# A change to a kernel

A Trainium2 kernel in Tile. Each change is traced through the code before it is run; then its result is given, and at the end why.

## The inputs

From the reference program:

~~~python
D_MODEL = 2048
BATCH = 1
SEQ = 256
DEPTH = 1
N_MIXERS = 2
GRID_W = 64
N_HEADS = 16
HEAD_DIM = D_MODEL // N_HEADS
WIN_H_MAX = 8
WIN_W = 16
CONV_WIDTH = 31
D_FF = 4 * D_MODEL
N_CONV_LAYERS = (DEPTH + N_MIXERS - 1) // N_MIXERS
N_NA_LAYERS = DEPTH // N_MIXERS
NORM_EPS = 1e-5
CHUNK = 64
HEAD_DIM_2 = 128
N_HEADS_SB = 8
N_HEADS_FOX = 8
W_SB = N_HEADS_SB * HEAD_DIM_2
W_FOX = N_HEADS_FOX * HEAD_DIM_2
MIX_WIDTH = W_SB + W_FOX
IN_COLS = 3 * W_SB + 3 * W_FOX + N_HEADS_FOX
D_FF_2 = 4 * D_MODEL
Q_BLOCK = 128
EPS = 1e-6
_drawn_inputs = setup_inputs
def setup_inputs(seed=0):
    out = dict(first_inputs(seed))
    for name, value in second_inputs(seed + 1).items():
        if name != "x":
            out[name + "_2"] = value
    return out
def setup_inputs(seed=0):
    import zlib
    import numpy as np
    out = dict(_drawn_inputs(seed))
    spreads = {}
    factors = {'norm_mix_g': 3.879,
     'norm_ffn_g': 2.925,
     'conv_b_pw1': 3.34,
     'conv_ln_g': 3.372,
     'conv_ln_b': 3.562,
     'conv_b_dw': 5.631,
     'conv_b_pw2': 5.415}
    for name, (base, spread) in spreads.items():
        noise = np.random.default_rng([zlib.crc32(name.encode()), seed]).standard_normal(out[name].shape)
        drawn = base * np.exp(spread * noise) if base else spread * noise
        out[name] = __import__('jax').numpy.asarray(drawn.astype(out[name].dtype))
    for name, factor in factors.items():
        out[name] = (out[name] * factor).astype(out[name].dtype)
    return out
~~~

## The kernel

This version passes the check below.

~~~python
from contextlib import ExitStack
import concourse.bass as bass
import concourse.tile as tile
from concourse import mybir
from concourse._compat import with_exitstack
from concourse.masks import make_identity
F32 = mybir.dt.float32
F32R = mybir.dt.float32r
AF = mybir.ActivationFunctionType
ALU = mybir.AluOpType
AX = mybir.AxisListType
PSUM = bass.MemoryType.PSUM
P = 128
T = 256
D = 2048
FF = 8192
KT = 31
PAD = 15
NB = 16
HD = 128
EPS1 = 1e-5
EPS2 = 1e-6
NEG = -3.0e38
N_PE = 4
N_PE_LAST = (10, 15)
LOADS = 3
SPLITS = 2
@with_exitstack
def kernel_body(
    ctx, tc, x, norm_mix_g, norm_ffn_g, final_norm_g, w_pw1, b_pw1, w_dw, b_dw,
    ln_g, ln_b, w_pw2, b_pw2, ffn_up, ffn_down, g_attn, w_in, b_f, g_out_sb,
    g_out_fox, w_out, g_mlp, w_up2, w_down2, g_final, out,
):
    nc = tc.nc
    x, out = x[0], out[0]
    norm_mix_g, norm_ffn_g, g_attn, g_mlp = (a[0] for a in (norm_mix_g, norm_ffn_g, g_attn, g_mlp))
    w_pw1, b_pw1, w_dw, b_dw, ln_g, ln_b, w_pw2, b_pw2 = (
        a[0] for a in (w_pw1, b_pw1, w_dw, b_dw, ln_g, ln_b, w_pw2, b_pw2))
    ffn_up, ffn_down, w_in, w_out, w_up2, w_down2 = (
        a[0] for a in (ffn_up, ffn_down, w_in, w_out, w_up2, w_down2))
    g_out_sb, g_out_fox = g_out_sb[0], g_out_fox[0]
    const = ctx.enter_context(tc.tile_pool(name="const", bufs=1))
    wpool = ctx.enter_context(tc.tile_pool(name="wpool", bufs=3))
    xpool = ctx.enter_context(tc.tile_pool(name="xpool", bufs=7))
    work = ctx.enter_context(tc.tile_pool(name="work", bufs=6))
    small = ctx.enter_context(tc.tile_pool(name="small", bufs=2))
    psum = ctx.enter_context(tc.tile_pool(name="psum", bufs=2, space=PSUM))
    def ps2(shape, name):
        return psum.tile(shape, F32, tag="ps2", name=name, bufs=2)
    def ps1(shape, name):
        return psum.tile(shape, F32, tag="ps1", name=name, bufs=4)
    def wk(shape, name):
        return work.tile(shape, F32, tag="wk", name=name)
    def xt_tile(name):
        return xpool.tile([P, 4, 2, T], F32R, tag="xt", name=name)
    state = {}
    ident = const.tile([P, P], F32, name="ident")
    ones = const.tile([P, P], F32, name="ones")
    ones_c = const.tile([P, P], F32, name="ones_c")
    fmask = const.tile([P, 3, P], F32, name="fmask")
    smask = const.tile([P, 3, P], F32, name="smask")
    tri = const.tile([P, P], F32, name="tri")
    col = const.tile([P, 4], F32, name="col")
    vt = const.tile([P, 176], F32, name="vt")
    wd = const.tile([P, NB, 32], F32, name="wd")
    bf16c = const.tile([16, 1], F32, name="bf16c")
    gcomb = const.tile([P, NB], F32, name="gcomb")
    res = const.tile([P, 2, D], F32, name="res")
    one_c, eps1_c, eps2_c, zero_c = (col[:, i:i + 1] for i in range(4))
    G_MIX, G_FFN, G_ATTN, G_MLP, G_FIN, B_DW, LN_G, LN_B = (16 * i for i in range(8))
    B_PW1, G_SB, G_FOX = 128, 160, 168
    def vcol(base, i):
        return vt[:, base + i:base + i + 1]
    def bcast_rows(v, name):
        t = xpool.tile([P, D], F32, tag="xt", name=name)
        nc.scalar.dma_start(out=t, in_=bass.AP(tensor=v.tensor, offset=v.offset, ap=[[0, P], [1, D]]))
        return t
    steps = []
    def unit_std(w, r0, c0):
        return ([(4, 512, 0, w[r0:r0 + 512, c0:c0 + 512])], "v")
    raws, parts = {}, {}
    def load(i):
        srcs, lo = steps[i][0]
        raw = wpool.tile([P, D], F32, tag="raw", name=f"raw{i}")
        for k, width, off, ap in srcs:
            dst = raw.rearrange("p (k c) -> p k c", k=k)
            n = ap.shape[1]
            nc.sync.dma_start(out=dst[:, :, off:off + n], in_=ap.rearrange("(k p) c -> p k c", p=P))
        raws[i] = raw
    def split(i):
        srcs, eng = steps[i][0]
        raw = raws.pop(i)
        hi = wpool.tile([P, D], F32R, tag="hi", name=f"hi{i}")
        lo = wpool.tile([P, D], F32R, tag="lo", name=f"lo{i}")
        nc.scalar.copy(hi, raw)
        e = nc.gpsimd if eng == "p" else nc.vector
        e.tensor_tensor(out=lo, in0=raw, in1=hi.bitcast(F32), op=ALU.subtract)
        k = srcs[0][0]
        parts[i] = (hi.rearrange("p (k c) -> p k c", k=k), lo.rearrange("p (k c) -> p k c", k=k))
    pending = []
    def defer(n, fn):
        pending.append([n, fn])
    def step(unit, fn):
        steps.append((unit, fn))
    def run_pending():
        for e in pending:
            e[0] -= 1
        while True:
            for j, e in enumerate(pending):
                if e[0] <= 0:
                    pending.pop(j)
                    e[1]()
                    break
            else:
                return
    def emit_all():
        nl = ns = 0
        for i, (unit, fn) in enumerate(steps):
            while nl < min(len(steps), i + LOADS + SPLITS):
                load(nl)
                nl += 1
                if ns < nl - LOADS:
                    split(ns)
                    ns += 1
            while ns < min(len(steps), i + SPLITS + 1):
                split(ns)
                ns += 1
            hi, lo = parts.pop(i)
            fn(hi, lo)
            run_pending()
        while pending:
            run_pending()
    mm = nc.tensor.matmul
    def split_act(src, hi, lo):
        nc.scalar.copy(hi, src)
        nc.vector.tensor_tensor(out=lo, in0=src, in1=hi.bitcast(F32), op=ALU.subtract)
    def transpose_chunk(src, h, c, gain, dst):
        pt = ps1([P, 4, P], f"pt{h}{c}")
        for k in range(4):
            nc.tensor.transpose(pt[:, k, :], src[:, k * P:(k + 1) * P], ident)
        xf = wk([P, 4, P], "xf")
        g = gain[:, 4 * c:4 * c + 4].unsqueeze(2).to_broadcast([P, 4, P])
        nc.vector.tensor_tensor(out=xf, in0=pt, in1=g, op=ALU.mult)
        split_act(xf, dst[:, :, 0, h * P:(h + 1) * P], dst[:, :, 1, h * P:(h + 1) * P])
    def newton(r, a, t):
        nc.vector.tensor_tensor(out=t, in0=r, in1=r, op=ALU.mult)
        nc.vector.tensor_tensor(out=t, in0=t, in1=a, op=ALU.mult)
        nc.vector.tensor_scalar(out=t, in0=t, scalar1=-0.5, scalar2=1.5, op0=ALU.mult, op1=ALU.add)
        nc.vector.tensor_tensor(out=r, in0=r, in1=t, op=ALU.mult)
    def rstd_of(ss, eps, name):
        a = small.tile([P, 2], F32, tag="rs_a", name="rs_a")
        t = small.tile([P, 2], F32, tag="rs_t", name="rs_t")
        r = small.tile([P, 2], F32, tag=name, name=name)
        nc.vector.tensor_reduce(out=a, in_=ss, axis=AX.X, op=ALU.add)
        nc.vector.tensor_scalar(out=a, in0=a, scalar1=1.0 / D, scalar2=eps, op0=ALU.mult, op1=ALU.add)
        nc.scalar.activation(out=t, in_=a, func=AF.Ln)
        nc.scalar.activation(out=r, in_=t, func=AF.Exp, scale=-0.5)
        newton(r, a, t)
        return r
    def sumsq(ss, h, c):
        junk = wk([P, 512], "junk")
        nc.scalar.activation(out=junk, in_=res[:, h, c * 512:(c + 1) * 512], func=AF.Square,
                             accum_out=ss[:, h, c:c + 1])
    def new_ss(name):
        return small.tile([P, 2, 4], F32, tag="ss", name=name, bufs=2)
    def ws_unit(ps, hi, lo, xt, kq, m0=0, nm=4):
        for m in range(nm):
            for k in range(4):
                wh, wl = hi[:, k, m * P:(m + 1) * P], lo[:, k, m * P:(m + 1) * P]
                o = ps[m]
                last = kq == 3 and k == 3
                if last:
                    mm(o[:, 0:T], wl, xt[:, k, 0, :], start=False, stop=False, skip_group_check=True)
                mm(o, wh, xt[:, k, :, :], start=(kq == 0 and k == 0), stop=last)
                if not last:
                    mm(o[:, 0:T], wl, xt[:, k, 0, :], start=False, stop=False, skip_group_check=True)
    def xs_unit(ps, hi, lo, xt, first, last):
        for h in range(2):
            tok = slice(h * P, (h + 1) * P)
            for k in range(4):
                xh, xl = xt[:, k, 0, tok], xt[:, k, 1, tok]
                mm(ps[h], xh, hi[:, k, :], start=(first and k == 0), stop=False)
                mm(ps[h], xh, lo[:, k, :], start=False, stop=False)
                mm(ps[h], xl, hi[:, k, :], start=False, stop=(last and k == 3))
    s1 = ExitStack()
    p1 = s1.enter_context(tc.tile_pool(name="stage1", bufs=1))
    def prologue():
        for h in range(2):
            for j in range(2):
                nc.sync.dma_start(out=res[:, h, j * 1024:(j + 1) * 1024],
                                  in_=x[h * P:(h + 1) * P, j * 1024:(j + 1) * 1024])
        make_identity(nc, ident)
        nc.vector.memset(col[:, 0:1], 1.0)
        nc.vector.memset(col[:, 1:2], EPS1)
        nc.vector.memset(col[:, 2:3], EPS2)
        nc.vector.memset(col[:, 3:4], 0.0)
        nc.vector.memset(ones, 1.0)
        va = wk([P, P], "va")
        vb = wk([P, P], "vb")
        for i, g in enumerate((norm_mix_g, norm_ffn_g, g_attn, g_mlp, final_norm_g, b_dw, ln_g, ln_b)):
            nc.scalar.dma_start(out=va[16 * i:16 * i + 16, :], in_=g.rearrange("(k p) -> k p", p=P))
        nc.scalar.dma_start(out=vb[0:32, :], in_=b_pw1.rearrange("(k p) -> k p", p=P))
        nc.scalar.dma_start(out=vb[32:40, :], in_=g_out_sb.rearrange("(k p) -> k p", p=P))
        nc.scalar.dma_start(out=vb[40:48, :], in_=g_out_fox.rearrange("(k p) -> k p", p=P))
        wdr = wpool.tile([P, D], F32, tag="raw", name="wdr")[0:KT, :]
        nc.scalar.dma_start(out=wdr, in_=w_dw)
        rowbc = bcast_rows(b_pw2, "bpw2")
        for j in range(2):
            nc.scalar.dma_start(out=bf16c[8 * j:8 * j + 8, :], in_=b_f.rearrange("o p -> p o"))
        ss0 = new_ss("ss0")
        for h in range(2):
            for c in range(4):
                sumsq(ss0, h, c)
        r = rstd_of(ss0, EPS1, "r0")
        pv = ps1([P, 512], "pv")
        nc.tensor.transpose(pv[:, 0:P], va, ident)
        nc.tensor.transpose(pv[:, P:176], vb[:48, :], ident[:48, :48])
        nc.scalar.copy(vt, pv[:, :176])
        xts = []
        for c in range(4):
            xt = xt_tile(f"xa{c}")
            xts.append(xt)
            for h in range(2):
                xn = wk([P, 512], "xn")
                src = res[:, h, c * 512:(c + 1) * 512]
                if h == 0:
                    nc.scalar.activation(out=xn, in_=src, func=AF.Copy, scale=r[:, h:h + 1])
                else:
                    nc.vector.tensor_scalar(out=xn, in0=src, scalar1=r[:, h:h + 1], scalar2=None, op0=ALU.mult)
                transpose_chunk(xn, h, c, vt[:, G_MIX:G_MIX + 16], xt)
        state["xa"] = xts
        pw = ps1([P, NB, 32], "pw")
        for cb in range(NB):
            nc.tensor.transpose(pw[:, cb, 0:KT], wdr[:, cb * P:(cb + 1) * P], ident[:KT, :KT])
        nc.vector.tensor_copy(wd[:, :, 0:KT], pw[:, :, 0:KT])
        for h in range(2):
            nc.gpsimd.tensor_tensor(out=res[:, h, :], in0=res[:, h, :], in1=rowbc, op=ALU.add)
        nc.gpsimd.memset(ones_c, 1.0 / 1024)
        nc.gpsimd.memset(fmask, 0.0)
        nc.gpsimd.memset(smask, 1.0)
        nc.gpsimd.memset(tri, -1.0)
        for b in (0, 2):
            nc.gpsimd.affine_select(out=fmask[:, b, :], in_=fmask[:, b, :], pattern=[[-1, P]],
                                    compare_op=ALU.is_ge, fill=NEG, base=0, channel_multiplier=1)
            nc.gpsimd.affine_select(out=smask[:, b, :], in_=smask[:, b, :], pattern=[[1, P]],
                                    compare_op=ALU.is_ge, fill=0.0, base=-1, channel_multiplier=-1)
        nc.gpsimd.affine_select(out=tri, in_=tri, pattern=[[-1, P]], compare_op=ALU.is_ge,
                                fill=0.0, base=0, channel_multiplier=1)
    xs_t = p1.tile([P, NB, T], F32, name="xs_t")
    u_t = [p1.tile([P, 2, T + 2 * PAD], F32, name=f"u{i}") for i in range(3)]
    acc0 = p1.tile([P, T], F32, name="acc0")
    acc1 = p1.tile([P, T], F32, name="acc1")
    acc2 = p1.tile([P, T], F32, name="acc2")
    s_bc = p1.tile([P, T], F32, name="s_bc")
    delta = p1.tile([P, T], F32, name="delta")
    lnr = p1.tile([P, T], F32, name="lnr")
    groups = [(2 * i, 2 * i + 1) for i in range(7)] + [(14,), (15,)]
    def glu(gi, ps):
        cbs = groups[gi]
        u = u_t[gi % 3]
        for i, cb in enumerate(cbs):
            sg = wk([P, T], "sg")
            nc.scalar.activation(out=sg, in_=ps[:, 2 + i, :], func=AF.Sigmoid, bias=vcol(B_PW1, 16 + cb))
            nc.vector.scalar_tensor_tensor(out=u[:, i, PAD:PAD + T], in0=ps[:, i, :], scalar=vcol(B_PW1, cb),
                                           in1=sg, op0=ALU.add, op1=ALU.mult)
    def diags(gi):
        cbs = groups[gi]
        n = N_PE if len(cbs) == 2 else N_PE_LAST[gi - 7]
        dg = []
        for i, cb in enumerate(cbs):
            for j in range(n):
                if len(dg) % 8 == 0:
                    t = p1.tile([P, 8, P], F32, tag="dg", name=f"dg{gi}", bufs=3)
                d = t[:, len(dg) % 8, :]
                nc.scalar.activation(out=d, in_=ident, func=AF.Copy, scale=wd[:, cb, j:j + 1])
                dg.append(d)
        return dg
    def stats(xs, last=False):
        sq = wk([P, T], "sq")
        nc.scalar.activation(out=sq, in_=xs, func=AF.Square)
        if not last:
            nc.gpsimd.tensor_tensor(out=acc1, in0=acc1, in1=xs, op=ALU.add)
            nc.gpsimd.tensor_tensor(out=acc2, in0=acc2, in1=sq, op=ALU.add)
        return sq
    def conv(gi):
        cbs = groups[gi]
        u = u_t[gi % 3]
        dg = state.pop(("dg", gi))
        ca = ps1([P, 2, T], f"ca{gi}")
        if len(cbs) == 2:
            n = N_PE
            for i in range(2):
                for j in range(n):
                    mm(ca[:, i, :], dg[i * n + j], u[:, i, j:j + T], start=(j == 0), stop=(j == n - 1))
            for j in range(n, KT):
                for i, cb in enumerate(cbs):
                    nc.vector.scalar_tensor_tensor(out=ca[:, i, :], in0=u[:, i, j:j + T],
                                                   scalar=wd[:, cb, j:j + 1], in1=ca[:, i, :],
                                                   op0=ALU.mult, op1=ALU.add)
            for i, cb in enumerate(cbs):
                v = xs_t[:, cb, :]
                if cb < 8:
                    nc.scalar.activation(out=v, in_=ca[:, i, :], func=AF.Identity, bias=vcol(B_DW, cb))
                    nc.gpsimd.tensor_tensor(out=acc0, in0=acc0, in1=v, op=ALU.add)
                else:
                    nc.vector.scalar_tensor_tensor(out=v, in0=ca[:, i, :], scalar=vcol(B_DW, cb), in1=s_bc,
                                                   op0=ALU.add, op1=ALU.subtract)
                    stats(v)
            if gi == 3:
                sp = ps1([P, T], "sp")
                mm(sp, ones_c, acc0, start=True, stop=True)
                nc.scalar.copy(s_bc, sp)
                nc.gpsimd.memset(ones_c, 1.0 / D)
                for cb in range(8):
                    nc.gpsimd.tensor_tensor(out=xs_t[:, cb, :], in0=xs_t[:, cb, :], in1=s_bc, op=ALU.subtract)
                    stats(xs_t[:, cb, :])
        else:
            cb = cbs[0]
            n = N_PE_LAST[gi - 7]
            for j in range(n):
                mm(ca[:, 0, :], dg[j], u[:, 0, j:j + T], start=(j == 0), stop=(j == n - 1))
            a = [wk([P, T], f"cv{i}") for i in range(2)]
            for j in range(n, KT):
                i = (j - n) % 2
                w = wd[:, cb, j:j + 1]
                src = u[:, 0, j:j + T]
                if j == n:
                    nc.vector.tensor_scalar(out=a[0], in0=src, scalar1=w, scalar2=vcol(B_DW, cb),
                                            op0=ALU.mult, op1=ALU.add)
                else:
                    nc.vector.scalar_tensor_tensor(out=a[i], in0=src, scalar=w, in1=s_bc if j == n + 1 else a[i],
                                                   op0=ALU.mult, op1=ALU.subtract if j == n + 1 else ALU.add)
            nc.vector.tensor_tensor(out=a[0], in0=a[0], in1=a[1], op=ALU.add)
            nc.vector.tensor_tensor(out=xs_t[:, cb, :], in0=ca[:, 0, :], in1=a[0], op=ALU.add)
            state["sq", cb] = stats(xs_t[:, cb, :], last=True)
    def layer_norm():
        e = ps1([P, 2, T], "lne")
        for i, rows in enumerate(((acc1, xs_t[:, 14, :], xs_t[:, 15, :]),
                                  (acc2, state.pop(("sq", 14)), state.pop(("sq", 15))))):
            for j, rr in enumerate(rows):
                mm(e[:, i, :], ones_c, rr, start=(j == 0), stop=(j == 2))
        nc.scalar.copy(delta, e[:, 0, :])
        a, t = wk([P, T], "ln_a"), wk([P, T], "ln_t")
        nc.vector.tensor_tensor(out=t, in0=delta, in1=delta, op=ALU.mult)
        nc.vector.scalar_tensor_tensor(out=a, in0=e[:, 1, :], scalar=EPS1, in1=t, op0=ALU.add, op1=ALU.subtract)
        nc.scalar.activation(out=t, in_=a, func=AF.Ln)
        nc.scalar.activation(out=lnr, in_=t, func=AF.Exp, scale=-0.5)
        newton(lnr, a, t)
        ys = [xt_tile(f"y{q}") for q in range(4)]
        for cb in range(NB):
            t = wk([P, T], "ln_x")
            nc.vector.tensor_tensor(out=t, in0=xs_t[:, cb, :], in1=delta, op=ALU.subtract)
            nc.vector.tensor_tensor(out=t, in0=t, in1=lnr, op=ALU.mult)
            y = wk([P, T], "ln_y")
            nc.scalar.activation(out=y, in_=t, func=AF.Silu, bias=vcol(LN_B, cb), scale=vcol(LN_G, cb))
            split_act(y, ys[cb // 4][:, cb % 4, 0, :], ys[cb // 4][:, cb % 4, 1, :])
        state["y"] = ys
    def stage1_group(gi):
        cbs = groups[gi]
        if len(cbs) == 2:
            for kq in range(4):
                c0 = cbs[0] * P
                unit = ([(4, 512, 0, w_pw1[kq * 512:(kq + 1) * 512, c0:c0 + 256]),
                         (4, 512, 256, w_pw1[kq * 512:(kq + 1) * 512, D + c0:D + c0 + 256])], "p")
                def fn(hi, lo, kq=kq):
                    if kq == 0:
                        state["pw1"] = ps2([P, 4, T], f"pw1_{gi}")
                        state["dg", gi] = diags(gi)
                    ps, xt = state["pw1"], state["xa"][kq]
                    for m in range(4):
                        for k in range(4):
                            wh, wl = hi[:, k, m * P:(m + 1) * P], lo[:, k, m * P:(m + 1) * P]
                            first = kq == 0 and k == 0
                            last = kq == 3 and k == 3
                            mm(ps[:, m, :], wh, xt[:, k, 0, :], start=first and m % 2 == 0, stop=False,
                               skip_group_check=True)
                            mm(ps[:, m, :], wh, xt[:, k, 1, :], start=False, stop=False, skip_group_check=True)
                            mm(ps[:, m, :], wl, xt[:, k, 0, :], start=False, stop=last, skip_group_check=True)
                    if kq == 3:
                        glu(gi, ps)
                        defer(2, lambda: conv(gi))
                step(unit, fn)
        else:
            for kq in range(2):
                c0 = cbs[0] * P
                unit = ([(8, 256, 0, w_pw1[kq * 1024:(kq + 1) * 1024, c0:c0 + P]),
                         (8, 256, P, w_pw1[kq * 1024:(kq + 1) * 1024, D + c0:D + c0 + P])], "p")
                def fn(hi, lo, kq=kq):
                    if kq == 0:
                        state["pw1"] = ps2([P, 4, T], f"pw1_{gi}")
                        state["dg", gi] = diags(gi)
                    ps = state["pw1"]
                    for m in range(2):
                        for k in range(8):
                            xt = state["xa"][(kq * 8 + k) // 4]
                            wh, wl = hi[:, k, m * P:(m + 1) * P], lo[:, k, m * P:(m + 1) * P]
                            o = ps[:, 2 * m, :]
                            mm(o, wh, xt[:, k % 4, 0, :], start=(kq == 0 and k == 0), stop=False)
                            mm(o, wh, xt[:, k % 4, 1, :], start=False, stop=False)
                            mm(o, wl, xt[:, k % 4, 0, :], start=False, stop=(kq == 1 and k == 7))
                    if kq == 1:
                        glu(gi, ps)
                        if gi == 7:
                            defer(1, lambda: conv(gi))
                        else:
                            conv(gi)
                            layer_norm()
                step(unit, fn)
    def post_chunk(c, ss, gain, xts, delay):
        for h in range(2):
            sumsq(ss, h, c)
        def tr():
            xt = xt_tile("xn")
            for h in range(2):
                transpose_chunk(res[:, h, c * 512:(c + 1) * 512], h, c, gain, xt)
            xts.append(xt)
            if len(xts) == 4 and "after" in state:
                state.pop("after")()
        defer(delay, tr)
    def pw2():
        def evac(ps, c):
            for h in range(2):
                r = res[:, h, c * 512:(c + 1) * 512]
                nc.vector.tensor_tensor(out=r, in0=ps[h], in1=r, op=ALU.add)
            if c == 0:
                state["ss"] = new_ss("ss1")
                state["xt"] = []
            post_chunk(c, state["ss"], vt[:, G_FFN:G_FFN + 16], state["xt"], 1)
            if c == 3:
                r = rstd_of(state["ss"], EPS1, "r1")
                r2 = small.tile([P, 2], F32, tag="rsq", name="rsq1")
                nc.vector.tensor_tensor(out=r2, in0=r, in1=r, op=ALU.mult)
                state["rsq"] = r2
                s1.close()
        order = [(q, c) for q in range(4) for c in (0, 1)] + [(q, c) for c in (2, 3) for q in range(4)]
        for q, c in order:
            def fn(hi, lo, q=q, c=c):
                if q == 0:
                    if c < 2:
                        state["pp", c] = [ps1([P, 512], f"pp{c}{h}") for h in range(2)]
                    else:
                        t = ps2([P, 2, 512], f"pp{c}")
                        state["pp", c] = [t[:, h, :] for h in range(2)]
                ps = state["pp", c]
                xs_unit(ps, hi, lo, state["y"][q], q == 0, q == 3)
                if q == 3:
                    evac(ps, c)
            step(unit_std(w_pw2, q * 512, c * 512), fn)
    def ffn(w_u, w_d, tail):
        NG = FF // 512
        def up(g):
            for kq in range(4):
                def fn(hi, lo, kq=kq):
                    if kq == 0:
                        state["up"] = [ps2([P, 2, 512], f"up{i}") for i in range(2)]
                    pss = state["up"]
                    ws_unit([pss[m // 2][:, m % 2, :] for m in range(4)], hi, lo, state["xt"][kq], kq)
                    if kq == 3:
                        act = xt_tile("act")
                        for i in range(2):
                            ps = pss[i]
                            t = wk([P, 2, T], "u_t")
                            nc.scalar.copy(t, ps[:, :, T:2 * T])
                            z = wk([P, 2, T], "u_z")
                            nc.vector.tensor_tensor(out=z, in0=ps[:, :, 0:T], in1=t, op=ALU.add)
                            nc.vector.scalar_tensor_tensor(out=z, in0=z, scalar=0.0, in1=z, op0=ALU.max, op1=ALU.mult)
                            split_act(z, act[:, 2 * i:2 * i + 2, 0, :], act[:, 2 * i:2 * i + 2, 1, :])
                        state["act", g] = act
                step(unit_std(w_u, kq * 512, g * 512), fn)
        def down(g):
            for c in range(4):
                def fn(hi, lo, c=c):
                    ps = [ps1([P, 512], f"dn{h}") for h in range(2)]
                    xs_unit(ps, hi, lo, state["act", g], True, True)
                    for h in range(2):
                        r = res[:, h, c * 512:(c + 1) * 512]
                        nc.vector.scalar_tensor_tensor(out=r, in0=ps[h], scalar=state["rsq"][:, h:h + 1], in1=r,
                                                       op0=ALU.mult, op1=ALU.add)
                    if g == NG - 1:
                        tail(c)
                    if c == 3:
                        state.pop(("act", g))
                step(unit_std(w_d, g * 512, c * 512), fn)
        up(0)
        for g in range(NG):
            if g + 1 < NG:
                up(g + 1)
            down(g)
    def ffn1_tail(c):
        if c == 0:
            state["ss"] = new_ss("ss2")
            state["xt"] = []
            nc.vector.tensor_tensor(out=gcomb, in0=vt[:, G_FIN:G_FIN + 16], in1=vt[:, G_ATTN:G_ATTN + 16], op=ALU.mult)
            state["row"] = bcast_rows(final_norm_g, "gfin1")
        post_chunk(c, state["ss"], gcomb, state["xt"], 1)
        if c == 3:
            state["r1"] = rstd_of(state["ss"], EPS1, "r1")
            state["after"] = second_norm
    def second_norm():
        r1, rowbc = state["r1"], state.pop("row")
        ss = new_ss("ss3")
        for c in range(4):
            for h in range(2):
                r = res[:, h, c * 512:(c + 1) * 512]
                nc.vector.scalar_tensor_tensor(out=r, in0=r, scalar=r1[:, h:h + 1], in1=rowbc[:, c * 512:(c + 1) * 512],
                                               op0=ALU.mult, op1=ALU.mult)
                sumsq(ss, h, c)
        r2 = rstd_of(ss, EPS2, "r2")
        rt = small.tile([P, 2], F32, tag="rt", name="rt")
        nc.vector.tensor_tensor(out=rt, in0=r1, in1=r2, op=ALU.mult)
        state["rt"] = rt
        pr = ps1([P, T], "pr")
        for h in range(2):
            dgr = wk([P, P], "dgr")
            nc.vector.tensor_scalar(out=dgr, in0=ident, scalar1=rt[:, h:h + 1], scalar2=None, op0=ALU.mult)
            mm(pr[:, h * P:(h + 1) * P], ones, dgr, start=True, stop=True)
        rb = state["ap"].tile([P, 2, T], F32, name="rb")
        nc.scalar.copy(rb[:, 0, :], pr)
        nc.scalar.activation(out=rb[:, 1, :], in_=pr, func=AF.Copy, scale=float(HD) ** -0.5)
        state["rb"] = rb
    s2 = ExitStack()
    def open_attention():
        ap = s2.enter_context(tc.tile_pool(name="attn", bufs=1))
        state["ap"] = ap
        wf = ap.tile([P, NB, 8], F32, name="wf")
        nc.scalar.dma_start(out=wf, in_=w_in[:, 6144:6152].rearrange("(k p) c -> p k c", p=P))
        state["wf"] = wf
    def forget_gate():
        ap, wf = state["ap"], state["wf"]
        pf = ps1([P, T], "pf")
        for kb in range(NB):
            rep = ap.tile([P, 16, 8], F32, tag="wfr", name="wfr", bufs=2)
            nc.vector.tensor_copy(rep, wf[:, kb, :].unsqueeze(1).to_broadcast([P, 16, 8]))
            wh = ap.tile([P, P], F32R, tag="wfh", name="wfh", bufs=2)
            wl = ap.tile([P, P], F32R, tag="wfl", name="wfl", bufs=2)
            split_act(rep.rearrange("p a b -> p (a b)"), wh, wl)
            xt = state["xt"][kb // 4]
            k = kb % 4
            mm(pf, wh, xt[:, k, 0, :], start=(kb == 0), stop=False)
            mm(pf, wh, xt[:, k, 1, :], start=False, stop=False)
            mm(pf, wl, xt[:, k, 0, :], start=False, stop=(kb == NB - 1))
        f = wk([16, T], "f_a")
        a = wk([16, T], "f_b")
        c16 = ap.tile([16, T], F32, name="c16")
        nc.vector.tensor_tensor(out=f, in0=pf[0:16, :], in1=state["rb"][0:16, 0, :], op=ALU.mult)
        nc.vector.tensor_scalar(out=f, in0=f, scalar1=bf16c, scalar2=None, op0=ALU.add)
        nc.scalar.activation(out=a, in_=f, func=AF.Abs)
        nc.scalar.activation(out=a, in_=a, func=AF.Exp, scale=-1.0)
        nc.scalar.activation(out=a, in_=a, func=AF.Ln, bias=one_c[0:16, :])
        nc.vector.scalar_tensor_tensor(out=f, in0=f, scalar=0.0, in1=a, op0=ALU.min, op1=ALU.subtract)
        nc.vector.memset(a, 1.0)
        nc.vector.tensor_tensor_scan(out=c16, data0=a, data1=f, initial=0.0, op0=ALU.mult, op1=ALU.add)
        state["c16"] = c16
    def attention(kind, grp, qk, v, mt):
        ap = state["ap"]
        qT, kT = qk
        out_steps = []
        for pair in range(2):
            st = {}
            heads = (2 * pair, 2 * pair + 1)
            def z_step(heads=heads, st=st):
                for h in heads:
                    z = ps1([P, 3, P], f"z{h}")
                    if kind == "fox":
                        hh = 4 * grp + h
                        lr = [wk([16, T], t) for t in ("lf", "rf")]
                        nc.vector.tensor_scalar(out=lr[0], in0=state["c16"], scalar1=ident[0:16, hh:hh + 1],
                                                scalar2=ident[0:16, 8 + hh:9 + hh], op0=ALU.mult, op1=ALU.subtract)
                        nc.vector.tensor_scalar(out=lr[1], in0=state["c16"], scalar1=ident[0:16, 8 + hh:9 + hh],
                                                scalar2=ident[0:16, hh:hh + 1], op0=ALU.mult, op1=ALU.add)
                        mm(z[:, 0, :], qT[:, h, 0:P], kT[:, h, 0:P], start=True, stop=False)
                        mm(z[:, 0, :], lr[0][:, 0:P], lr[1][:, 0:P], start=False, stop=True)
                        o = z[:, 1:3, :]
                        mm(o, qT[:, h, P:T], kT[:, h, :], start=True, stop=False)
                        mm(o, lr[0][:, P:T], lr[1], start=False, stop=True)
                        zm = ap.tile([P, 3, P], F32, tag="at", name="zm", bufs=6)
                        nc.vector.tensor_tensor(out=zm, in0=z, in1=fmask, op=ALU.add)
                        mx = small.tile([P, 2], F32, tag="mx", name="mx")
                        nc.vector.tensor_reduce(out=mx[:, 0:1], in_=zm[:, 0, :], axis=AX.X, op=ALU.max)
                        nc.vector.tensor_reduce(out=mx[:, 1:2], in_=zm[:, 1:3, :], axis=AX.XY, op=ALU.max)
                        nc.vector.tensor_scalar(out=mx, in0=mx, scalar1=-1.0, scalar2=None, op0=ALU.mult)
                        sm = small.tile([P, 2], F32, tag="sm", name="sm")
                        pe = ap.tile([P, 3, P], F32, tag="at", name="pe", bufs=6)
                        nc.scalar.activation(out=pe[:, 0, :], in_=zm[:, 0, :], func=AF.Exp, bias=mx[:, 0:1],
                                             accum_out=sm[:, 0:1])
                        nc.scalar.activation(out=pe[:, 1:3, :], in_=zm[:, 1:3, :], func=AF.Exp, bias=mx[:, 1:2],
                                             accum_out=sm[:, 1:2])
                        nc.vector.reciprocal(out=sm, in_=sm)
                        nc.vector.tensor_scalar(out=pe[:, 0, :], in0=pe[:, 0, :], scalar1=sm[:, 0:1], scalar2=None,
                                                op0=ALU.mult)
                        nc.vector.tensor_scalar(out=pe[:, 1:3, :], in0=pe[:, 1:3, :], scalar1=sm[:, 1:2], scalar2=None,
                                                op0=ALU.mult)
                        st["p", h] = pe
                    else:
                        mm(z[:, 0:2, :], kT[:, h, 0:P], qT[:, h, :], start=True, stop=True, skip_group_check=True)
                        mm(z[:, 2, :], kT[:, h, P:T], qT[:, h, P:T], start=False, stop=True, skip_group_check=True)
                        e = ap.tile([P, 3, P], F32, tag="at", name="e", bufs=6)
                        nc.scalar.activation(out=e, in_=z, func=AF.Abs)
                        nc.scalar.activation(out=e, in_=e, func=AF.Exp, scale=-1.0)
                        nc.scalar.activation(out=e, in_=e, func=AF.Ln, bias=one_c)
                        nc.vector.scalar_tensor_tensor(out=e, in0=z, scalar=0.0, in1=e, op0=ALU.max, op1=ALU.add)
                        nc.vector.tensor_tensor(out=e, in0=e, in1=smask, op=ALU.mult)
                        st["e", h] = e
                        st["z", h] = z
            def mid_step(heads=heads, st=st):
                for h in heads:
                    if kind == "fox":
                        pe = st["p", h]
                        pt = ps1([P, 3, P], "pT")
                        for b in range(3):
                            nc.tensor.transpose(pt[:, b, :], pe[:, b, :], ident)
                        a = ap.tile([P, 3, P], F32, tag="at", name="pTs", bufs=6)
                        nc.scalar.copy(a, pt)
                    else:
                        z, e = st["z", h], st["e", h]
                        mm(z[:, 0:2, :], tri, e[:, 0:2, :], start=False, stop=True, skip_group_check=True)
                        mm(z[:, 2, :], tri, e[:, 2, :], start=False, stop=True, skip_group_check=True)
                        mm(z[:, 1, :], state["negones"], e[:, 2, :], start=False, stop=True, skip_group_check=True)
                        a = ap.tile([P, 3, P], F32, tag="at", name="a", bufs=6)
                        nc.scalar.activation(out=a, in_=z, func=AF.Exp)
                        nc.vector.tensor_tensor(out=a, in0=a, in1=smask, op=ALU.mult)
                    st["a", h] = a
            def av_step(heads=heads, st=st):
                o = ps1([P, 2, T], "o")
                for i, h in enumerate(heads):
                    a = st["a", h]
                    if kind == "fox":
                        b01, b2 = a[:, 0:2, :], a[:, 2, :]
                    else:
                        b01, b2 = a[:, 0:2, :], a[:, 2, :]
                    mm(o[:, i, :], v[:, 0, h * HD:(h + 1) * HD], b01, start=(i == 0), stop=True, skip_group_check=True)
                    mm(o[:, i, P:T], v[:, 1, h * HD:(h + 1) * HD], b2, start=False, stop=True, skip_group_check=True)
                sq = wk([P, 2, T], "osq")
                nc.scalar.activation(out=sq, in_=o, func=AF.Square)
                st["o"], st["sq"] = o, sq
            def norm_step(heads=heads, st=st):
                o, sq = st["o"], st["sq"]
                m = ps1([P, 2, T], "om")
                mm(m, state["ones_h"], sq, start=True, stop=True)
                l, r, t = wk([P, 2, T], "hl"), wk([P, 2, T], "hr"), wk([P, 2, T], "ht")
                nc.scalar.activation(out=l, in_=m, func=AF.Ln, bias=eps2_c)
                nc.scalar.activation(out=r, in_=l, func=AF.Exp, scale=-0.5)
                nc.vector.tensor_tensor(out=t, in0=r, in1=r, op=ALU.mult)
                nc.vector.scalar_tensor_tensor(out=t, in0=m, scalar=EPS2, in1=t, op0=ALU.add, op1=ALU.mult)
                nc.vector.tensor_scalar(out=t, in0=t, scalar1=-0.5, scalar2=1.5, op0=ALU.mult, op1=ALU.add)
                nc.vector.tensor_tensor(out=r, in0=r, in1=t, op=ALU.mult)
                for i, h in enumerate(heads):
                    g = vcol(G_FOX if kind == "fox" else G_SB, 4 * grp + h)
                    nc.vector.scalar_tensor_tensor(out=l[:, i, :], in0=o[:, i, :], scalar=g, in1=r[:, i, :],
                                                   op0=ALU.mult, op1=ALU.mult)
                split_act(l, mt[:, heads[0]:heads[0] + 2, 0, :], mt[:, heads[0]:heads[0] + 2, 1, :])
            out_steps += [z_step, mid_step, av_step, norm_step]
        return out_steps
    GROUPS = (("fox", 0), ("fox", 1), ("sb", 0), ("sb", 1))
    def mixer():
        def proj(kind, grp, gi):
            base = 0 if kind == "sb" else 3072
            for which in (0, 1):
                for kq in range(4):
                    def fn(hi, lo, kq=kq, which=which):
                        ap = state["ap"]
                        if kq == 0:
                            state["pj"] = [ps2([P, 2, 512], f"pj{i}") for i in range(2)]
                        pss = state["pj"]
                        ws_unit([pss[m // 2][:, m % 2, :] for m in range(4)], hi, lo, state["xt"][kq], kq)
                        if kq == 3:
                            dst = ap.tile([P, 4, T], F32, tag="qk", name=f"qk{which}", bufs=4)
                            rb = state["rb"][:, 1 - which:2 - which, :].to_broadcast([P, 2, T])
                            for i in range(2):
                                t = wk([P, 2, T], "q_t")
                                nc.scalar.copy(t, pss[i][:, :, T:2 * T])
                                nc.vector.tensor_tensor(out=t, in0=pss[i][:, :, 0:T], in1=t, op=ALU.add)
                                nc.vector.tensor_tensor(out=dst[:, 2 * i:2 * i + 2, :], in0=t, in1=rb, op=ALU.mult)
                            state["qk", gi, which] = dst
                            if gi == 0 and which == 0:
                                defer(1, forget_gate)
                    step(unit_std(w_in, kq * 512, base + 1024 * which + 512 * grp), fn)
            for kq in range(4):
                def fn(hi, lo, kq=kq):
                    ap = state["ap"]
                    if kq == 0:
                        state["pjv"] = [ps1([P, 512], f"pv{h}") for h in range(2)]
                    xs_unit(state["pjv"], hi, lo, state["xt"][kq], kq == 0, kq == 3)
                    if kq == 3:
                        v = ap.tile([P, 2, 512], F32, tag="v", name="v", bufs=2)
                        for h in range(2):
                            nc.scalar.activation(out=v[:, h, :], in_=state["pjv"][h], func=AF.Copy,
                                                 scale=state["rt"][:, h:h + 1])
                        mt = xt_tile("mt")
                        state["mt", gi] = mt
                        sts = attention(kind, grp, (state["qk", gi, 0], state["qk", gi, 1]), v, mt)
                        for n, s in zip((1, 2, 3, 4, 5, 6, 7, 8), sts):
                            defer(n, s)
                step(unit_std(w_in, kq * 512, base + 2048 + 512 * grp), fn)
        for gi, (kind, grp) in enumerate(GROUPS):
            proj(kind, grp, gi)
        rows = {0: 1024, 1: 1536, 2: 0, 3: 512}
        for c in range(4):
            for gi in range(3):
                def fn(hi, lo, gi=gi, c=c):
                    if gi == 0:
                        state["wo"] = [ps1([P, 512], f"wo{h}") for h in range(2)]
                    xs_unit(state["wo"], hi, lo, state["mt", gi], gi == 0, gi == 2)
                    if gi == 2:
                        for h in range(2):
                            r = res[:, h, c * 512:(c + 1) * 512]
                            nc.vector.tensor_tensor(out=r, in0=state["wo"][h], in1=r, op=ALU.add)
                step(unit_std(w_out, rows[gi], c * 512), fn)
        for c in range(4):
            def fn(hi, lo, c=c):
                ps = [ps1([P, 512], f"wo{h}") for h in range(2)]
                xs_unit(ps, hi, lo, state["mt", 3], True, True)
                for h in range(2):
                    r = res[:, h, c * 512:(c + 1) * 512]
                    nc.vector.tensor_tensor(out=r, in0=ps[h], in1=r, op=ALU.add)
                if c == 0:
                    state["ss"] = new_ss("ss4")
                    state["xt"] = []
                post_chunk(c, state["ss"], vt[:, G_MLP:G_MLP + 16], state["xt"], 1)
                if c == 3:
                    r = rstd_of(state["ss"], EPS2, "r1")
                    r2 = small.tile([P, 2], F32, tag="rsq", name="rsq2")
                    nc.vector.tensor_tensor(out=r2, in0=r, in1=r, op=ALU.mult)
                    state["rsq"] = r2
            step(unit_std(w_out, rows[3], c * 512), fn)
    def ffn2_tail(c):
        if c == 0:
            state["ss"] = new_ss("ss5")
            state["row"] = bcast_rows(g_final, "gfin2")
        rowbc = state["row"]
        for h in range(2):
            sumsq(state["ss"], h, c)
        for h in range(2):
            r = res[:, h, c * 512:(c + 1) * 512]
            nc.vector.tensor_tensor(out=r, in0=r, in1=rowbc[:, c * 512:(c + 1) * 512], op=ALU.mult)
        if c == 3:
            r = rstd_of(state["ss"], EPS2, "r1")
            for cc in range(2):
                for h in range(2):
                    v = res[:, h, cc * 1024:(cc + 1) * 1024]
                    if h == 0:
                        nc.scalar.activation(out=v, in_=v, func=AF.Copy, scale=r[:, h:h + 1])
                    else:
                        nc.vector.tensor_scalar(out=v, in0=v, scalar1=r[:, h:h + 1], scalar2=None, op0=ALU.mult)
                    eng = nc.sync if h == 0 else nc.scalar
                    eng.dma_start(out=out[h * P:(h + 1) * P, cc * 1024:(cc + 1) * 1024], in_=v)
    for gi in range(len(groups)):
        stage1_group(gi)
    pw2()
    ffn(ffn_up, ffn_down, ffn1_tail)
    mixer()
    ffn(w_up2, w_down2, ffn2_tail)
    first_ffn = steps[48][1]
    def opened(hi, lo):
        open_attention()
        ones_h = state["ap"].tile([P, P], F32, name="ones_h")
        nc.gpsimd.memset(ones_h, 1.0 / HD)
        negones = state["ap"].tile([P, P], F32, name="negones")
        nc.gpsimd.memset(negones, -1.0)
        state["ones_h"], state["negones"] = ones_h, negones
        first_ffn(hi, lo)
    steps[48] = (steps[48][0], opened)
    with tc.manual_schedule():
        nc.gpsimd.memset(acc0, 0.0)
        nc.gpsimd.memset(acc1, 0.0)
        nc.gpsimd.memset(acc2, 0.0)
        for u in u_t:
            nc.gpsimd.memset(u, 0.0)
        prologue()
        emit_all()
    s2.close()
_INS = ["x", "norm_mix_g", "norm_ffn_g", "final_norm_g", "conv_w_pw1", "conv_b_pw1", "conv_w_dw",
        "conv_b_dw", "conv_ln_g", "conv_ln_b", "conv_w_pw2", "conv_b_pw2", "ffn_w_up", "ffn_w_down",
        "g_attn_2", "w_in_2", "b_f_2", "g_out_sb_2", "g_out_fox_2", "w_out_2", "g_mlp_2", "w_up_2",
        "w_down_2", "g_final_2"]
_OUTS = [((1, 256, 2048), "float32")]
def kernel(**inputs):
    import numpy as _np
    import concourse.bacc as _bacc
    import concourse.tile as _tile
    from concourse import mybir as _mybir
    from concourse.bass_utils import run_bass_kernel_spmd as _run
    nc = _bacc.Bacc("TRN2", target_bir_lowering=False, num_devices=1)
    arrays, args = {}, []
    for name in _INS:
        a = _np.ascontiguousarray(inputs[name])
        arrays[f"in_{name}_dram"] = a
        args.append(nc.dram_tensor(f"in_{name}_dram", a.shape, _mybir.dt.from_np(a.dtype), kind="ExternalInput").ap())
    for i, (shape, dtype) in enumerate(_OUTS):
        dt = _mybir.dt.from_np(_np.dtype(dtype))
        args.append(nc.dram_tensor(f"out_{i}_dram", shape, dt, kind="ExternalOutput").ap())
    with _tile.TileContext(nc) as tc:
        kernel_body(tc, *args)
    r = _run(nc, [arrays], core_ids=[0])
    got = tuple(r.results[0][f"out_{i}_dram"] for i in range(len(_OUTS)))
    return got[0]
~~~

## The check

Each version is built for the chip and then run in the instruction-level simulator with its race detector on. The run must end, and the outputs must be finite and agree with the reference within bounds. A version can fail by a data race, a semaphore race, a deadlock, NaN or inf, wrong values, a read of memory that it has not written, or a refusal by the build. The simulator fills memory that was never written with NaN and refuses most reads of bytes that still belong to an earlier tile. Tile gives a tile its slot at its first write; tiles of one tag take their slots in the order in which the code first writes them, while other ready work may be reordered; a deadlock over slots is found when the kernel is built.

## Change 1, to the kernel above

~~~diff
--- before.py
+++ after.py
@@ -297,6 +297,13 @@
                     nc.vector.scalar_tensor_tensor(out=ca[:, i, :], in0=u[:, i, j:j + T],
                                                    scalar=wd[:, cb, j:j + 1], in1=ca[:, i, :],
                                                    op0=ALU.mult, op1=ALU.add)
+            defer(4 if gi < 6 else 1, lambda: conv_out(gi, ca))
+        else:
+            state["dgl", gi] = dg
+            conv_last(gi, ca)
+    def conv_out(gi, ca):
+        cbs = groups[gi]
+        if True:
             for i, cb in enumerate(cbs):
                 v = xs_t[:, cb, :]
                 if cb < 8:
@@ -314,7 +321,9 @@
                 for cb in range(8):
                     nc.gpsimd.tensor_tensor(out=xs_t[:, cb, :], in0=xs_t[:, cb, :], in1=s_bc, op=ALU.subtract)
                     stats(xs_t[:, cb, :])
-        else:
+    def conv_last(gi, ca):
+        cbs, u, dg = groups[gi], u_t[gi % 3], state.pop(("dgl", gi))
+        if True:
             cb = cbs[0]
             n = N_PE_LAST[gi - 7]
             for j in range(n):
~~~

### Trace

1. The hunks.
   - Hunk 1: inside `conv`, the two-block branch now ends with `defer(4 if gi < 6 else 1, lambda: conv_out(gi, ca))`. The single-block branch stores `state["dgl", gi]` and calls `conv_last(gi, ca)`. The bias, subtract and stats code moves under `def conv_out(gi, ca)`. It touches `ca` (tag "ps1", 4 slots, one bank each), `xs_t`, `acc0`, `acc1`, `acc2`, `s_bc`, `ones_c`, and "wk" through `stats`.
   - Hunk 2: the old `else:` becomes `def conv_last(gi, ca)`, which takes `u` and pops `dg` itself.

2. Names and binding. `conv_out` uses `gi`, `ca`, its own `cbs`, and outer tiles; it does not use `u`, `dg` or `n`. The lambda captures `gi` and `ca`, which are locals of one call of `conv`, so there is no late binding to a loop variable. `conv_last` reads `cbs, u, dg = groups[gi], u_t[gi % 3], state.pop(("dgl", gi))`, and the key is set one line before the call. It then sets `cb` and `n` itself. All names resolve.

3. When does each piece run? Group gi below 7 has steps 4gi to 4gi+3.
   - At step 4gi+3, `defer(2, ...)` is decremented to 1 by that step's `run_pending`. At step 4gi+4 it reaches 0 and `conv(gi)` runs.
   - `conv` appends its entry inside the `while True` scan, after the decrement loop, so it stays at 4. It then goes 3, 2, 1, 0 and runs at step 4gi+8.
   - gi=0: conv at step 4, conv_out at step 8. gi=3: 16 and 20. gi=5: 24 and 28.
   - gi=6: conv at 28, count 1, conv_out at 29.

4. Does `conv(gi+1)` come before `conv_out(gi)`, both being due at step 4gi+8? The output entry is appended at 4gi+4 and the next conv at 4gi+7. The scan takes the lowest j with `e[0] <= 0`, so `conv_out(gi)` is first. At step 29, `conv_out(6)` was appended at 28 and `conv(7)` within step 29's fn, so again the output is first. Step 31 calls `conv(8)` and `layer_norm()` directly, with nothing left pending from the convolution.

5. "ps1" slots. Can a longer-held `ca` starve an allocation? Between `conv(gi)` and `conv_out(gi)` the intervening step functions allocate only "ps2", "wk" and "dg". At step 20, `ca3`, `sp` and `ca4` take slots: at most three of four. At the end `ca8` and `lne` are needed, with `ca7` already read. The first `pw2` units take four ps1 tiles whose predecessors all have earlier last readers. No cycle over slots arises.

6. Contents of `ca` while held. Do later matmuls with `start` clear or overwrite its bank? The PSUM page of the Trainium skill says `first_mm` clears bits, not data, over the bank written. A live `ca` also shares its bank with no other tile. The vector additions into `ca` precede the deferred reads and are accesses of the same tile, so Tile orders them.

7. `s_bc` before use. It is written by `nc.scalar.copy(s_bc, sp)` in `conv_out(3)` at step 20. Its first reader in a later block is `conv_out(4)` at step 24 (`in1=s_bc`), then `conv_out(5)` at 28, `conv_out(6)` and `conv_last(7)` at 29 and `conv_last(8)` at 31. Had `conv` itself read it, `conv(4)` at step 20 would still come after `conv_out(3)`. The write precedes every read.

8. Sums. `acc0` receives blocks 0 to 7 through `conv_out(0..3)` in order. The matmul on `ones_c` comes after the last add in that same call, and `nc.gpsimd.memset(ones_c, 1.0 / D)` follows as an ordered write after a read. `acc1` and `acc2` receive blocks 0 to 13, the last at step 29, before `layer_norm` at 31. Blocks 14 and 15 enter as separate rows. Each is counted once.

9. `u` and "dg". The matmuls and the 27 vector taps still run in `conv(gi)`, so `u_t[gi % 3]` is read when it was before, ahead of `glu(gi+3)`. Diagonal tiles are last read there too: `diags(7)` takes two tiles, read at step 29, and `diags(8)` at step 30 takes two more of three slots, after earlier readers have been issued.

10. "wk" ring of 6. `sq` of block 14 is held from step 29 to `layer_norm`. Later first writes are the sigmoid tile, `cv0`, `cv1`, and `sq` of 15: five live at most. `ln_a` comes after the matmuls that read both squares. Moving the squares of blocks 12 and 13 to step 29 puts them before block 14's square, and their readers follow at once.

11. Engines. The moved operands are unchanged: ScalarE and VectorE read `ca`, while GpSimd touches only SBUF tiles (`acc0`, `acc1`, `acc2`, `xs_t`, `sq`, `s_bc`, `ones_c`). The Trainium skill's bar on GpSimd reaching PSUM is kept.

12. Weighing: no step leaves a fault open. The riskiest new access is the delayed read of `ca` together with `s_bc` in `conv_out(4)`. It is closed by the count of 4 from `defer(4 if gi < 6 else 1, ...)` and the list order, which place it at step 24, after step 20. The forecast is a pass, the arithmetic being the same and only later.

Verdict before the run: it passes the check (chance of passing: 94 in 100).

### Result

The version passed the check.

## Why change 1 passed

A near version read memory that it had not written, or went out of bounds:

~~~text
RuntimeError: Attempt to read data for sbuf tensor xs_t_88 (id: 18) accessed memory that's uninitialized
~~~

From that version to this one:

~~~diff
--- before.py
+++ after.py
@@ -298,5 +298,5 @@
                                                    scalar=wd[:, cb, j:j + 1], in1=ca[:, i, :],
                                                    op0=ALU.mult, op1=ALU.add)
-            defer(4, lambda: conv_out(gi, ca))
+            defer(4 if gi < 6 else 1, lambda: conv_out(gi, ca))
         else:
             state["dgl", gi] = dg
~~~

The riskiest place is the tail. `xs_t` is never set in advance, and `conv_out` alone writes blocks 0 to 13. Group 6 holds blocks 12 and 13. Its last unit is step 27, where `defer(2, lambda: conv(gi))` makes `conv(6)` run at step 28. The single-block groups take only two steps each, 28 to 29 and 30 to 31, and `layer_norm()` is called directly inside step 31.

With a count of 4 for every group, as in the near version, `conv_out(6)` falls due at step 32. `layer_norm` then reads `xs_t[:, cb, :]` for blocks 12 and 13 before their writer is emitted. The message names `xs_t` but not the reader; it is likely the subtraction of `delta` there. `defer(4 if gi < 6 else 1, lambda: conv_out(gi, ca))` brings group 6 forward to step 29, two steps ahead.

Groups 0 to 5 end by step 28. The rule comes from the code: emission order decides which write precedes a read, and a deferred writer must be emitted before the direct call that reads its result. The near run shows that only the tail count was changed between failure and pass.

On a chip. No chip run of this version is shown, and a pass in the simulator leaves that open.

The trace in hindsight. Steps 3 and 8 decided it: step 3 counted "conv at 28, count 1, conv_out at 29", and step 8 put the last sums "at step 29, before `layer_norm` at 31". Both recount correctly. Step 12 ranked `conv_out(4)` as riskiest; the near run points to `conv_out(6)` and the shorter tail instead, though the trace had closed that too. The result settles, for the simulator, the slot and ring doubts of steps 5, 9 and 10. No step rested on left-out lines.

To carry over. When a block's final write is deferred by a fixed count of steps, recount the delay for the last groups, where units are fewer, against the direct call that reads all the blocks.
